# A change to a kernel

A Trainium2 kernel in raw Bass. Each change is traced through the code before it is run; then its result is given, and at the end why.

## The inputs

From the reference program:

~~~python
D_MODEL = 1024
BATCH = 1
SEQ = 256
DEPTH = 4
N_MIXERS = 3
HEAD_DIM = 64
ROT_DIM = HEAD_DIM // 4
ROPE_THETA = 500000.0
NORM_EPS = 1e-6
D_FF = 4 * D_MODEL
DIFF_HEADS = D_MODEL // (2 * HEAD_DIM)
DIFF_QK_WIDTH = DIFF_HEADS * 2 * HEAD_DIM
DIFF_V_DIM = 2 * HEAD_DIM
DIFF_IN = 2 * DIFF_QK_WIDTH + DIFF_HEADS * DIFF_V_DIM
DENSE_Q_BLOCK = 128
MOBA_HEADS = D_MODEL // HEAD_DIM
MOBA_BLOCK = 256
MOBA_TOPK = 3
MOBA_Q_CHUNK = 32
MOBA_IN = 3 * MOBA_HEADS * HEAD_DIM
SWA_HEADS = D_MODEL // HEAD_DIM
SWA_KV_HEADS = SWA_HEADS // 8
SWA_WINDOW = 128
SWA_Q_BLOCK = SWA_WINDOW
SWA_IN = (SWA_HEADS + 2 * SWA_KV_HEADS) * HEAD_DIM
N_DIFF = (DEPTH + 2) // 3
N_MOBA = (DEPTH + 1) // 3
N_SWA = DEPTH // 3
DEPTH_2 = 2
D_MIX = D_MODEL
CONV_WIDTH = D_MIX // 4
CONV_GROUPS = 4
CONV_K = 31
MLA_HEADS = 8
MLA_NOPE = 64
MLA_ROPE = 32
MLA_QK = MLA_NOPE + MLA_ROPE
MLA_V = 64
MLA_WIDTH = MLA_HEADS * MLA_V
Q_LORA = 768
KV_LORA = 256
ROPE_THETA_2 = 10000.0
Q_BLOCK = 128
def setup_inputs(seed=0):
    out = dict(first_inputs(seed))
    for name, value in second_inputs(seed + 1).items():
        if name != "x":
            out[name + "_2"] = value
    return out
def setup_inputs(seed=0):
    import zlib
    import numpy as np
    out = dict(_drawn_inputs(seed))
    spreads = {}
    factors = {'conv_b_2': 4.944,
     'conv_ln_g_2': 4.622,
     'conv_ln_b_2': 8.0,
     'conv_pw_b_2': 6.974,
     'q_norm_g_2': 8.0,
     'kv_norm_g_2': 3.597,
     'qk_q_g_2': 8.0,
     'qk_k_g_2': 8.0,
     'sg_ln_g_2': 8.0,
     'sg_ln_b_2': 8.0,
     'branch_norm_g_2': 2.853}
    for name, (base, spread) in spreads.items():
        noise = np.random.default_rng([zlib.crc32(name.encode()), seed]).standard_normal(out[name].shape)
        drawn = base * np.exp(spread * noise) if base else spread * noise
        out[name] = __import__('jax').numpy.asarray(drawn.astype(out[name].dtype))
    for name, factor in factors.items():
        out[name] = (out[name] * factor).astype(out[name].dtype)
    return out
~~~

## The kernel

This version passes the check below. Parts that the changes do not touch are left out, as marked.

~~~python
import math
from contextlib import ExitStack
import concourse.bass as bass
import numpy as np
from concourse import mybir
FP32 = mybir.dt.float32
FP32R = mybir.dt.float32r
INT32 = mybir.dt.int32
BF16 = mybir.dt.bfloat16
ALU = mybir.AluOpType
ACT = mybir.ActivationFunctionType
AXIS = mybir.AxisListType
P = 128
SEQ, D = 256, 1024
TT = SEQ // P
KT = D // P
FF = 4 * D
DEPTH, DEPTH_2 = 4, 2
HEAD = 64
# ... lines 20 to 32 left out
CW, SGW, MLAW = 256, 256, 512
# ... lines 34 to 37 left out
A0, GLU0, ZC0, CQ0, CKV0, KR0, ZM0, U0, V0, ZS0 = 0, 256, 512, 768, 1536, 1792, 1824, 2336, 2592, 2848
BLOCKS_2 = [("w_in_2", GLU0 - CW, KT, 512), ("w_in_2", CQ0 + 256, KT, 512), ("w_in_2", ZC0, KT, 512),
            ("w_in_2", CKV0, KT, KVL + ROPE2), ("w_in_2", U0, KT, 512), ("w_uq_2", 0, QL // P, 384), ("w_ukv_2", 0, KVL // P, 512),
            ("w_uq_2", 384, QL // P, 384), ("w_ukv_2", 512, KVL // P, 512), ("w_in_2", ZM0, KT, MLAW),
            ("w_in_2", ZS0, KT, SGW), ("conv_pw_w_2", 0, CW // P, CW)]
# ... lines 43 to 52 left out
ROWS_A = [("conv_w_2", DEPTH_2 * CONV_K * 2), ("conv_b_2", DEPTH_2 * 2)]
ROWS_B = [("attn_norm_g", DEPTH * KT), ("mlp_norm_g", DEPTH * KT), ("diff_subln_g", 2), ("norm_g_2", DEPTH_2 * KT),
          ("q_norm_g_2", DEPTH_2 * 6), ("kv_norm_g_2", DEPTH_2 * 2), ("branch_norm_g_2", DEPTH_2 * KT),
          ("sg_b_2", DEPTH_2 * 4), ("final_norm_g", KT), ("conv_ln_g_2", DEPTH_2 * 2),
          ("conv_ln_b_2", DEPTH_2 * 2)]
N_ROWS_A = sum(n for _, n in ROWS_A)
N_ROWS_B = sum(n for _, n in ROWS_B)
ROW_AT = {}
for _rows in (ROWS_A, ROWS_B):
    _at = 0
    for _name, _n in _rows:
        ROW_AT[_name] = _at
        _at += _n
SPREAD_2 = [("conv_pw_b_2", CW), ("sg_ln_g_2", SGW), ("sg_ln_b_2", SGW),
# ... lines 67 to 76 left out
    def one(self, k=1):
        self.n += k
        return self.sem, k
    def after(self, k=1):
        self.n += k
        return self.sem, self.n
    def now(self, back=0):
        return self.sem, self.n - back
# ... lines 85 to 108 left out
        self.vacant, self.filled, self.emptied = {}, {}, {}
# ... lines 110 to 125 left out
        self.emptied = [self.of[f"emptied{p}"] for p in range(10)]
# ... lines 127 to 130 left out
def build(nc, a, out):
    ctx = ExitStack()
    with ctx:
        def sb(name, shape, dt=FP32):
            return ctx.enter_context(nc.sbuf_tensor(name, shape, dt))
# ... lines 136 to 167 left out
        qkv = sb("qkv", [P, TT, IN_COLS])
# ... lines 169 to 174 left out
        colsB = sb("colsB", [P, N_ROWS_B])
# ... lines 176 to 178 left out
        wsg = sb("wsg", [P, DEPTH_2, 4, P])
        pos_i = sb("pos_i", [P, TT], INT32)
        pos = sb("pos", [P, TT])
        inv = sb("inv", [P, HALF])
        cos1 = sb("cos1", [P, TT, HALF])
        sin1 = sb("sin1", [P, TT, HALF])
        cs2 = sb("cs2", [P, 2, TT, HALF2])
        ang = sb("ang", [P, TT, HALF])
        turns_of = sb("turns_of", [P, TT, HALF])
        rope_tmp = sb("rope_tmp", [P, 4 * TT * 8 * HALF])
        lams = sb("lams", [P, 4])
        neglam = sb("neglam", [P, 2])
        ss = sb("ss", [P, 12])
        var = sb("var", [P, 12])
        lnv = sb("lnv", [P, 12])
        guess = sb("guess", [P, 12])
        fix = sb("fix", [P, 12])
        rstd = sb("rstd", [P, 12])
        ss16 = sb("ss16", [P, 32])
        lnv16 = sb("lnv16", [P, 32])
        guess16 = sb("guess16", [P, 32])
        fix16 = sb("fix16", [P, 32])
        var16 = sb("var16", [P, 32])
        rstd16 = sb("rstd16", [P, 32])
        mx = sb("mx", [P, 2, 2, 2])
        negm = sb("negm", [P, 2, 2, 2])
        snk = sb("snk", [P, 8, 2, 2])
        eps = sb("eps", [P, 2])
        gains_c = sb("gains_c", [P, DEPTH_2, 2])
        negr = sb("negr", [P, 16])
        floors = sb("floors", [P, HEAD_PAIRS, TT])
        sums = sb("sums", [P, 8, 2, 2])
# ... lines 211 to 216 stand in the diff
        def risen(part):
            return qkv[:, 1, part * 512:(part + 1) * 512].rearrange("p (j n) -> p j n", j=2)
        def risen_to(x, b, part):
            return x[:, b, part:part + 3:2, :]
        lamv = kfull[:, 0, 0:4 * P].rearrange("p (a n) -> p a n", a=4)
        conv_hi, conv_lo = (qkv_r[:, :, c:c + CW] for c in (GLU0, A0))
        pair = [ctx.enter_context(nc.psum_tensor(f"pair{i}", [P, 2, BANK], FP32)) for i in range(4)]
        sem_names = ["raw_loaded0", "raw_loaded1", "raw_loaded2", "hi_split", "lo_split", "block_used",
                     "filled0", "filled1", "filled2", "filled3", "filled4", "filled5", "filled6", "filled7", "filled8",
                     "filled9",
                     "emptied0", "emptied1", "emptied2", "emptied3", "emptied4", "emptied5", "emptied6", "emptied7", "emptied8",
                     "emptied9",
                     "x_loaded0", "x_loaded1", "first_loaded0", "first_loaded1", "first_loaded2", "first_loaded3", "second_loaded0", "second_loaded1", "params_loaded", "lambdas_loaded", "tables_loaded", "gains_first", "rows_loaded", "mixing_loaded", "gains_loaded", "spread_loaded",
                     "pool_step", "consts_made", "mixing_masked", "dve_step", "angles_ready", "sines_ready", "lams_summed", "lams_ready", "params_ready",
# ... lines 231 to 237 stand in the diff
        def slot(buf, s, T, w, at=0):
            return buf[:, s, at:at + T * w].rearrange("p (t n) -> p t n", t=T)
        def halves(n):
            return [slice(0, n // 2), slice(n // 2, n)]
        def first_part(i):
            n = KT * BANK // FIRST_PARTS
            return slice(i * n, (i + 1) * n)
        def block_plan():
            full, plan = KT * BANK, []
            for mixer in MIXERS:
                plan += [(halves(KT * w), 1 if mixer == "swa" else 2) for _, w in in_blocks(mixer)] + [(halves(full), 1)] * (2 + 2 * (FF // BANK))
            for _ in range(DEPTH_2):
                for group in IN_SLOT_2:
                    sizes = [BLOCKS_2[b][2] * BLOCKS_2[b][3] for b in group]
                    parts = halves(sizes[0]) if len(group) == 1 else [slice(0, sizes[0]), slice(sizes[0], sum(sizes))]
                    plan.append((parts, len(group)))
                plan += [(halves(full), 2), (halves(full), 1)]
            return plan
        def uses_before(blocks):
            uses = []
            for mixer in MIXERS:
                uses += [2] * (len(in_blocks(mixer)) + 2 + 2 * (FF // BANK))
            for _ in range(DEPTH_2):
                uses += [2 * len(group) for group in IN_SLOT_2] + [2, 2]
            return sum(uses[:blocks])
        def gain(name, layer, n=KT):
            at = ROW_AT[name] + layer * n
            return lambda kt: colsB[:, at + kt:at + kt + 1]
        def gain_latent(layer):
            q, kv = gain("q_norm_g_2", layer, 6), gain("kv_norm_g_2", layer, 2)
            return lambda kt: q(kt) if kt < 6 else kv(kt - 6)
# ... lines 269 to 273 left out
        def param2(name):
            at, n = SPREAD_AT[name]
            return spread[:, at:at + n]
        def lanes(ap, shape):
            return ap.to_broadcast(shape)
# ... lines 279 to 287 left out
        FIRST_PARTS = 4
# ... lines 289 to 470 left out
        def heads(mixer, hp, c):
            if mixer == "mla":
                return [(part[0:QK2, hp % 2, c, :], part[0:QK2, hp % 2, 2 + c, :]) for part in (qk_hi, qk_lo)]
            rows = slice(c * HEAD, (c + 1) * HEAD)
            if mixer != "swa":
                return [(part[rows, hp // 2 % 2, hp % 2, :], part[rows, hp // 2 % 2, 2 + hp % 2, :]) for part in (qk_hi, qk_lo)]
            k = hp // 4
            return [(part[rows, 0, hp % 4, :], part[rows, 1, k, :]) for part in (qk_hi, qk_lo)]
# ... lines 479 to 501 left out
        def y_tile(kt):
# ... lines 503 to 507 left out
            return lambda tt: qkv[:, tt, U0 + (kt - 6) * P:U0 + (kt - 5) * P]
        def branch(n):
            return [qkv[:, :, ZC0:ZC0 + CW], qbuf[:, :, 0:MLAW], qkv[:, :, U0:U0 + SGW]][n]
# ... lines 511 to 550 left out
        def _(act):
# ... lines 552 to 649 left out
            def exponentials(mixer, hp, done):
# ... lines 651 to 657 left out
                m.then_inc(*done)
# ... lines 659 to 822 left out
            def second(layer):
# ... lines 824 to 832 left out
                for step in scalar_steps():
# ... lines 834 to 836 left out
                    elif what == "glu":
                        act.wait_ge(*written[0])
                        act.activation(qkv[:, :, GLU0:GLU0 + CW], qkv[:, :, GLU0:GLU0 + CW], ACT.Sigmoid)\
# ... lines 840 to 851 left out
                    elif what == "shared":
                        act.wait_ge(*t["rstd_ready"].after())
                        kr = qkv[:, :, KR0:KR0 + ROPE2].unsqueeze(2)
                        act.activation(kfull[:, :, :].rearrange("p t (h d) -> p t h d", d=QK2)[:, :, :, NOPE:QK2],
                                       lanes(kr, [P, TT, H2, ROPE2]), ACT.Copy).then_inc(*t["shared_key_copied"].one())
# ... lines 857 to 860 left out
                    elif what == "conv_silu":
                        act.wait_ge(*t.filled[5].after())
                        g, b = gain("conv_ln_g_2", layer, 2), gain("conv_ln_b_2", layer, 2)
                        for ct in range(2):
                            m = act.activation(qkv[:, ct, 0:CW], pair_tile(5, ct), ACT.Silu, scale=g(ct), bias=b(ct))
                        m.then_inc(*t.emptied[5].one())
                        conv_read = t.emptied[5].now()
                        act.activation(qkv[:, :, ZC0:ZC0 + CW], qkv[:, :, ZC0:ZC0 + CW], ACT.Silu).then_inc(*t["zsilu_ready"].one())
# ... lines 869 to 883 left out
                    elif what == "gelu":
                        act.wait_ge(*written[4])
                        for c in (V0, U0):
                            act.activation(qkv[:, :, c:c + SGW], qkv[:, :, c:c + SGW], ACT.Gelu_apprx_tanh)\
                                .then_inc(*t["gelu_ready"].one())
                        act.preload_act_table_set(LOG_AND_EXP)
                    elif what == "conv_operand":
                        act.wait_ge(*conv_read)
                        act.activation(conv_hi, qkv[:, :, 0:CW], ACT.Copy).then_inc(*t["conv_hi_ready"].one())
                    elif what == "gates":
                        act.wait_ge(*written[10])
                        for c, w in ((ZS0, SGW), (ZM0, MLAW)):
# ... lines 896 to 905 left out
                    elif what == "branches":
                        act.wait_ge(*t["branches_ready"].after())
                        if n == 0:
                            sum_squares([branch(x)[:, tt, :] for x in (0, 2) for tt in range(TT)], 8,
                                        [ypad[:, ct, CONV_K - 1:] for ct in range(2)])
                            roots([(TT, CW), (TT, SGW)], 8)
# ... lines 912 to 928 left out
                if layer == DEPTH_2 - 1:
                    passed()
            def load_rows(tile_at, rows, base, sem):
                for name, n in rows:
                    v = a[name]
                    at = ROW_AT[name] - base
# ... lines 935 to 937 left out
            def late_columns(uses):
                act.wait_ge(*uses.filled["late"])
                act.activation(wsg[:, :, :, :].rearrange("p l g t -> p l (g t)"), pair[3][:, :, :], ACT.Copy)\
# ... lines 941 to 943 left out
                act.activation(colsB[:, N_FIRST:], pair[2][:, 1, 0:N_ROWS_B - N_FIRST], ACT.Copy).then_inc(*uses.empty("late_rows"))
# ... lines 945 to 954 left out
            act.activation(colsB[:, 0:N_FIRST], pair[2][:, 0, 0:N_FIRST], ACT.Copy).then_inc(*t.emptied[2].one())
# ... lines 956 to 969 left out
            for layer in range(DEPTH_2):
                second(layer)
        @block.tensor
        def _(pe):
# ... lines 974 to 1046 left out
            def accumulate(x_hi, x_lo, first, last, order, eighth=None, closing=False, operand=None, tiles=range(4), ending=False):
# ... lines 1048 to 1051 left out
                for u in some:
# ... lines 1053 to 1069 left out
                    elif ending and (n, f) == (1, 3):
                        m.then_inc(*t["last_tile"].one())
# ... lines 1072 to 1125 left out
            def score_products(mixer, hp):
                p = score_pair(mixer, hp)
                for rows, cols, keys in ((slice(P, 2 * P), slice(P, 3 * P), SEQ), (slice(0, P), slice(0, P), P)):
                    for i, j in ((0, 0), (0, 1), (1, 0)):
                        for c in range(2):
                            parts = heads(mixer, hp, c)
                            pe.matmul(pair[p][:, c, cols], parts[i][0][:, rows], parts[j][1][:, 0:keys],
# ... lines 1133 to 1368 left out
            def second(layer):
                for step in tensor_steps():
                    what, n = step[0], step[1]
                    if what == "in":
                        block_products(layer, n, step[2])
                    elif what == "conv_in":
                        free(0)
                        if layer == 0:
                            keep_busy(pair[0][:, 0, :], BUSY_CONV)
                        pe.wait_ge(*t["glu_ready"].after())
                        for ct in range(2):
                            for tt in range(TT):
                                m = pe.transpose(pair[0][:, 0, ct * SEQ + tt * P:ct * SEQ + (tt + 1) * P], conv_tile(ct)(tt),
                                                 ident[:, :])
                        m.then_inc(*t.filled[0].one())
                    elif what == "latents":
                        pe.wait_ge(*t.emptied[2].now(1))
                        pe.wait_ge(*t.emptied[3].now())
                        turn(range(0, 4), 0, latent_tile)
                        turn(range(4, 8), 1, latent_tile)
                    elif what == "conv_norm":
                        pe.wait_ge(*t["tap_added"].after(2 * CONV_K))
                        free(4)
                        conv_centred = t.emptied[4].now()
                        for ct in range(2):
                            for tt in range(TT):
                                m = pe.transpose(pair[1][:, 0, tt * CW + ct * P:tt * CW + (ct + 1) * P],
                                                 yacc[:, ct, tt * P:(tt + 1) * P], ident[:, :])
                        m.then_inc(*t.filled[4].one())
                    elif what == "conv_operand":
                        pe.wait_ge(*conv_centred)
                        turn(range(2), 5, conv_tile)
                    elif what == "pw":
# ... lines 1402 to 1408 stand in the diff
                                m = pe.matmul(pair[1][:, 1, tt * SGW + g * 64:tt * SGW + (g + 1) * 64], wsg[:, layer, g, :],
                                              qkv[:, tt, V0 + g * 64:V0 + (g + 1) * 64], start=True, stop=True)
                        m.then_inc(*t.filled[5].one())
                    elif what == "y":
                        pe.wait_ge(*t["y_ready"].after())
                        if n == 0:
                            turn(range(0, 2), 8, y_tile)
                            turn(range(2, 4), 9, y_tile)
                        else:
                            turn(range(4, 8), 0, y_tile)
                    elif what == "out":
                        if step[2] == 0:
                            turned(*((8, 9) if n == 0 else (0,)))
                        accumulate(xhi, xlo, n == 0, n == 1, BY_COLUMNS, step[2], n == 1 and layer < DEPTH_2 - 1,
                                   tiles=range(4 * n, 4 * n + 4), ending=n == 1 and layer == DEPTH_2 - 1)
                    elif what == "heads":
                        turn_head_pair(n)
                    else:
                        mix_tokens("mla", [step])
            def turn_late(uses):
                pe.wait_ge(sems["mixing_masked"], 1)
                pe.wait_ge(*uses.vacant["late"])
                for layer in range(DEPTH_2):
                    for g in range(4):
                        m = pe.transpose(pair[3][:, layer, g * P:(g + 1) * P], wsg[:, layer, g, :], ident[:, :])
                m.then_inc(*uses.fill("late"))
            def turn_late_rows(uses):
                pe.wait_ge(sems["rows_loaded"], 16 * (len(ROWS_A) + len(ROWS_B) - 1))
                pe.wait_ge(*uses.vacant["late_rows"])
                n = N_ROWS_B - N_FIRST
                pe.transpose(pair[2][:, 0, 0:N_ROWS_A], rows_taps, ident[:, :])
# ... lines 1440 to 1454 left out
            for layer in range(DEPTH_2):
# ... lines 1456 to 1458 left out
        def _(dve):
# ... lines 1460 to 1463 left out
            def chain(m):
                m.then_inc(*t["dve_step"].one())
                step()
# ... lines 1467 to 1503 left out
            def refined(dst, minus_half_x, y, factor):
                chain(dve.tensor_tensor(factor, minus_half_x, y, ALU.mult))
                chain(dve.tensor_tensor(factor, factor, y, ALU.mult))
                return dve.scalar_tensor_tensor(out=dst, in0=factor, scalar=1.5, in1=y, op0=ALU.add, op1=ALU.mult)
            def variances(widths, root=True, at=0):
# ... lines 1509 to 1511 left out
                for n, w in widths:
                    m = dve.tensor_scalar(var[:, at:at + n], ss[:, at:at + n], part / w, part * EPS, ALU.mult, ALU.add)
                    at += n
                if root:
                    chain(m)
# ... lines 1517 to 1519 left out
                else:
                    chain(m)
                    chain(dve.reciprocal(rstd[:, some], var[:, some]))
            def norm(g, add, root=True, waiting=1, launch=False, halves_apart=False):
                for n in range(2):
                    if add:
                        used(1)
                        add(n)
# ... lines 1528 to 1539 left out
            def rope(view, n, half, tables, place):
                shape = [P, TT, n, half]
                x1, x2 = view(0, half), view(half, 2 * half)
                c1, s2, c2, s1 = [lanes(table.unsqueeze(2), shape) for table in tables]
# ... lines 1544 to 1549 left out
                return dve.tensor_tensor(x2, tmp[2], tmp[3], ALU.add)
# ... lines 1551 to 1569 left out
            def row_shifts(mixer, hp):
# ... lines 1571 to 1575 left out
                if mixer == "swa":
                    dve.tensor_tensor(m, m, lanes(sinks8[:, 2 * hp:2 * hp + 2].unsqueeze(2), [P, 2, 2]), ALU.max)\
# ... lines 1578 to 1585 left out
                if mixer == "swa":
                    ins.then_inc(*t["dve_step"].one())
                    step()
                    ins = dve.tensor_tensor(snk[:, hp, :, :], negm[:, b, :, :],
                                            lanes(sinks[:, 2 * hp:2 * hp + 2].unsqueeze(2), [P, 2, 2]), ALU.add)
                ins.then_inc(*t["shift_ready"].one())
            def probs(hp, uses):
                b = hp % 2
                dve.wait_ge(*uses.emptied[f"scores{hp}"])
                chain(dve.reciprocal(rinv[:, hp, 1, :], sums[:, hp, 1, :]))
                chain(dve.scalar_tensor_tensor(out=rinv[:, hp, 0, :], in0=sums[:, hp, 0, :], scalar=neglam[:, t.lam:t.lam + 1],
                                               in1=rinv[:, hp, 1, :], op0=ALU.mult, op1=ALU.mult))
                for tt, cols in ((0, slice(0, P)), (1, slice(P, 3 * P))):
                    m = dve.scalar_tensor_tensor(out=sm[:, b, 0, cols], in0=sm[:, b, 1, cols], scalar=rinv[:, hp, 0, tt:tt + 1],
                                                 in1=sm[:, b, 0, cols], op0=ALU.mult, op1=ALU.add)
# ... lines 1601 to 1604 left out
            def normed_probs(hp):
                b = hp % 2
                chain(dve.reciprocal(rinv[:, hp, :, :], sums[:, hp, :, :]))
# ... lines 1608 to 1619 left out
            def outputs(mixer, q):
                p = outputs_at(q)
                pairs = slice(2 * q, 2 * q + 2)
                if mixer == "swa":
                    dve.wait_ge(*t["sink_ready"].after())
                    chain(dve.tensor_tensor(sums[:, pairs, :, :], sums[:, pairs, :, :], snk[:, pairs, :, :], ALU.add))
                divided_outputs(mixer, q, t.filled[p].after(), t.emptied[p].one())
            def divided_outputs(mixer, q, ready, done):
                pairs = slice(2 * q, 2 * q + 2)
                chain(dve.reciprocal(rinv[:, pairs, :, :], sums[:, pairs, :, :]))
                dve.wait_ge(*ready)
                for tt in range(TT):
                    src = pair[1][:, q % 2, :].rearrange("p (j t c d) -> p j t c d", j=2, t=TT, c=2)[:, :, tt]
                    m = dve.tensor_tensor(o_at(mixer, q)[:, tt, :].rearrange("p (j c d) -> p j c d", j=2, c=2), src,
                                          lanes(rinv[:, pairs, :, tt].unsqueeze(3), [P, 2, 2, V2]), ALU.mult)
                m.then_inc(*done)
# ... lines 1636 to 1693 left out
            def biased_results(n, done):
                c0, w = in_blocks("swa")[n]
                for tt in range(TT):
                    used(1)
                    m = dve.scalar_tensor_tensor(out=qkv[:, tt, c0:c0 + w], in0=pair[2 + n % 2][:, tt, 0:w],
                                                 scalar=rstd[:, tt:tt + 1], in1=swab[:, c0:c0 + w], op0=ALU.mult, op1=ALU.add)
                m.then_inc(*done)
            def rotated_keys():
                chain(rotate_heads(D, 2))
# ... lines 1703 to 1707 left out
            def mix_swa():
                uses, written = None, {}
                for what, n, *_ in swa_vector_steps():
# ... lines 1711 to 1733 left out
                    elif what == "outputs":
                        pairs = slice(2 * n, 2 * n + 2)
                        dve.wait_ge(*t["sink_ready"].after())
                        chain(dve.tensor_tensor(sums[:, pairs, :, :], sums[:, pairs, :, :], snk[:, pairs, :, :], ALU.add))
# ... lines 1738 to 1743 left out
            def roots16(n, w, at=0, more=EPS):
                some = slice(at, at + n)
                chain(dve.tensor_scalar(var16[:, some], ss16[:, some], -0.5 / w, -0.5 * more, ALU.mult, ALU.add))
                dve.wait_ge(*t["guess16_ready"].after())
                return refined(rstd16[:, some], var16[:, some], guess16[:, some], fix16[:, some])
            def add_out(n):
                cols = slice(n * BANK, (n + 1) * BANK)
                dve.tensor_tensor(h[:, :, cols], pair[2 + n][:, :, :], h[:, :, cols], ALU.add).then_inc(*t.emptied[2 + n].one())
            def add_mlp(n):
                cols = slice(n * BANK, (n + 1) * BANK)
                for tt in range(TT):
                    m = dve.scalar_tensor_tensor(out=h[:, tt, cols], in0=pair[2 + n][:, tt, :], scalar=rstd[:, tt:tt + 1],
                                                 in1=h[:, tt, cols], op0=ALU.mult, op1=ALU.add)
                m.then_inc(*t.emptied[2 + n].one())
            def mlp():
                def up(j):
                    if t["alo_written"].n:
                        dve.wait_ge(*t["alo_written"].now())
                    for part in range(2):
                        used(1)
                        dve.wait_ge(*t["small_copied"].after())
                        dve.tensor_tensor(rising(part), pair[part][:, :, 0:SEQ], rising(part), ALU.add)\
# ... lines 1766 to 1786 left out
            def statistics(src):
                for tt in range(TT):
                    m = dve.bn_stats(bn6[:, tt, :], src(tt))
                chain(m)
# ... lines 1791 to 1793 left out
            def normalize(src, dst, centred):
                dve.wait_ge(*t["var_ready"].now())
                chain(dve.tensor_scalar(var[:, 6:6 + TT], bn2[:, :, 1], EPS, -0.5, ALU.add, ALU.mult))
                dve.wait_ge(*t["guess_ready"].after())
                some = slice(6, 6 + TT)
                chain(refined(rstd[:, some], var[:, some], guess[:, some], fix[:, some]))
# ... lines 1800 to 1802 left out
            def convolve(layer, taps):
                at = layer * CONV_K * 2
                for k in taps:
                    for half in range(2):
                        w, y = colsA[:, at + 2 * k + half:at + 2 * k + half + 1], ypad[:, half, k:k + SEQ]
                        if k == 0:
                            bias = ROW_AT["conv_b_2"] + 2 * layer + half
                            m = dve.tensor_scalar(yacc[:, half, :], y, w, colsA[:, bias:bias + 1], ALU.mult, ALU.add)
                        else:
                            dve.wait_ge(*t["tap_added"].now(1))
                            m = dve.scalar_tensor_tensor(out=yacc[:, half, :], in0=y, scalar=w, in1=yacc[:, half, :],
                                                         op0=ALU.mult, op1=ALU.add)
# ... lines 1815 to 1818 left out
            def sum_heads(n, g):
# ... lines 1820 to 1822 left out
                dve.tensor_reduce(ss16[:, at:at + 8], squares, AXIS.X, ALU.add).then_inc(*t["sum16_ready"].one())
# ... lines 1824 to 1827 left out
            def prepare(n, g):
                at, x = 16 * n + 8 * g, heads_of(n, g)
                dve.wait_ge(*t["sum16_ready"].now())
                if n == 0:
                    chain(roots16(8, 1, at, QK2 * EPS))
                    chain(dve.tensor_scalar(negr[:, at:at + 8], rstd16[:, at:at + 8], -1.0, None, ALU.mult))
                    return
                chain(roots16(8, QK2, at))
                r = rstd16[:, at:at + 8].rearrange("p (t h) -> p t h", t=TT).unsqueeze(3)
                dve.tensor_tensor(x, x, lanes(r, [P, TT, H2 // 2, QK2]), ALU.mult).then_inc(*t["k_ready"].one())
# ... lines 1838 to 1847 left out
            def conv_turned(tt):
                return pair[1][:, 0, tt * CW:(tt + 1) * CW]
            def mixing_values(tt):
                return qkv[:, tt, V0:V0 + SGW]
# ... lines 1852 to 1857 left out
            def second(layer):
# ... lines 1859 to 1864 left out
                if layer == 0:
                    chain(dve.memset(ypad[:, :, 0:CONV_K - 1], 0.0))
                for what, n, *rest in vector_steps():
# ... lines 1868 to 1870 left out
                    elif what == "glu":
                        dve.wait_ge(*t["sig_ready"].after())
                        dve.tensor_tensor(qkv[:, :, A0:A0 + CW], qkv[:, :, A0:A0 + CW], qkv[:, :, GLU0:GLU0 + CW], ALU.mult)\
# ... lines 1874 to 1886 left out
                    elif what == "conv_norm":
                        normalize(conv_turned, qkv[:, :, 0:CW], t.emptied[4])
# ... lines 1889 to 1892 left out
                        sum_heads(n, rest[0])
                    elif what == "prep":
                        prepare(n, rest[0])
                    elif what == "heads":
                        heads_lo(layer, n)
                    elif what == "conv_operand":
                        t.filled[5].n += 1
                        t.emptied[5].n += 1
                        dve.wait_ge(*t["conv_hi_ready"].after())
                        dve.tensor_tensor(conv_lo, qkv[:, :, 0:CW], conv_hi.bitcast(FP32), ALU.subtract).then_inc(*t["conv_lo_ready"].one())
                    elif what == "pw":
                        used()
                        for tt in range(TT):
                            m = dve.tensor_tensor(yacc[:, tt, :], pair[3][:, tt, 0:CW], param2("conv_pw_b_2"), ALU.add)
                        m.then_inc(*t.emptied[3].one())
                        pw_done = t.emptied[3].now()
                    elif what == "branch_mla":
                        for q in range(2):
                            dve.wait_ge(*t.emptied[outputs_at(q)].now())
                        dve.wait_ge(*t["zsilu_ready"].now())
                        dve.tensor_tensor(qbuf[:, :, 0:MLAW], qbuf[:, :, 0:MLAW], qkv[:, :, ZM0:ZM0 + MLAW], ALU.mult)\
                            .then_inc(*t["branches_ready"].one())
                    elif what == "branch_gates":
                        dve.wait_ge(*pw_done)
                        dve.wait_ge(*t["zsilu_ready"].after(3))
                        chain(dve.tensor_tensor(qkv[:, :, ZC0:ZC0 + CW], qkv[:, :, ZC0:ZC0 + CW], yacc[:, :, :], ALU.mult))
                        dve.tensor_tensor(qkv[:, :, U0:U0 + SGW], qkv[:, :, U0:U0 + SGW], qkv[:, :, ZS0:ZS0 + SGW], ALU.mult)\
                            .then_inc(*t["branches_ready"].one())
                    elif what == "v_stats":
                        dve.wait_ge(*t["gelu_ready"].after(2))
                        statistics(mixing_values)
                    elif what == "v_norm":
# ... lines 1925 to 1938 stand in the diff
                            for tt in range(TT):
                                at = (8 if n == 0 else 2) + 2 * i + tt
                                m = dve.tensor_scalar(branch(x)[:, tt, :], branch(x)[:, tt, :], rstd[:, at:at + 1], None, ALU.mult)
                        m.then_inc(*t["y_ready"].one())
                    elif what == "y":
                        g = gain_branch(layer)
                        if n == 0:
                            turn_split(range(0, 2), 8, g)
                            turn_split(range(2, 4), 9, g)
                        else:
                            turn_split(range(4, 8), 0, g)
                    elif what == "out_results":
                        passed()
                    elif what == "split":
                        split((n,))
                    else:
                        mix_tokens("mla", [(what, n, *rest)])
            t.filled[2].n += 1
            dve.wait_ge(*t.emptied[2].after())
            def late_parameters(uses):
                dve.wait_ge(sems["tables_loaded"], 16 * TABLES)
                dve.tensor_scalar(sinks8[:, :], sinks[:, :], 1.0 / SCALE["swa"], None, ALU.mult).then_inc(*t["dve_step"].one())
                dve.wait_ge(*uses.emptied["late_rows"])
                own, of_final = (slice(ROW_AT[name], ROW_AT[name] + KT) for name in ("norm_g_2", "final_norm_g"))
                dve.tensor_tensor(colsB[:, own], colsB[:, own], colsB[:, of_final], ALU.mult).then_inc(*t["params_ready"].one())
                for i, init in enumerate(LAMBDA_INIT.values()):
                    at = ROW_AT["diff_subln_g"] + i
                    dve.tensor_scalar(subg[:, i:i + 1], colsB[:, at:at + 1], 1.0 - init, None, ALU.mult)\
                        .then_inc(*t["params_ready"].one())
            def sum_lambdas():
                dve.wait_ge(sems["lambdas_loaded"], 16 * len(LAMBDAS))
                for n in range(2):
                    m = dve.tensor_tensor(lamv[:, 2 * n, :], lamv[:, 2 * n, :], lamv[:, 2 * n + 1, :], ALU.mult)
                chain(m)
                for n in range(2):
                    m = dve.tensor_reduce(lams[:, 2 * n:2 * n + 2], lamv[:, 2 * n, :].rearrange("p (s d) -> p s d", d=HEAD),
                                          AXIS.X, ALU.add)
                m.then_inc(*t["lams_summed"].one())
            def angles():
                dve.wait_ge(sems["params_loaded"], 16 * PARAMS)
                chain(dve.tensor_copy(pos[:, :], pos_i[:, :]))
                for tt in range(TT):
                    m = dve.tensor_scalar(ang[:, tt, :], inv[:, :], pos[:, tt:tt + 1], None, ALU.mult)
                chain(m)
                chain(dve.tensor_scalar(turns_of[:, :, :], ang[:, :, :], 1.0 / (2 * math.pi), ROUND, ALU.mult, ALU.add))
                chain(dve.tensor_scalar(turns_of[:, :, :], turns_of[:, :, :], -ROUND, None, ALU.add))
                for part in TURN_PARTS:
                    chain(dve.scalar_tensor_tensor(out=ang[:, :, :], in0=turns_of[:, :, :], scalar=-part, in1=ang[:, :, :],
                                                   op0=ALU.mult, op1=ALU.add))
                chain(dve.tensor_scalar(cos1[:, :, :], ang[:, :, :], math.pi / 2, None, ALU.add))
                chain(dve.tensor_scalar(turns_of[:, :, :], cos1[:, :, :], math.pi, -2 * math.pi, ALU.is_gt, ALU.mult))
                chain(dve.tensor_tensor(cos1[:, :, :], cos1[:, :, :], turns_of[:, :, :], ALU.add))
                dve.tensor_scalar(sin1[:, :, :], ang[:, :, :], PI_BELOW, -PI_BELOW, ALU.min, ALU.max).then_inc(*t["dve_step"].one())
                dve.tensor_scalar(cos1[:, :, :], cos1[:, :, :], PI_BELOW, -PI_BELOW, ALU.min, ALU.max).then_inc(*t["angles_ready"].one())
            def lambdas():
                dve.wait_ge(*t["lams_ready"].after())
                chain(dve.tensor_tensor(neglam[:, :], lams[:, 2:4], lams[:, 0:2], ALU.subtract))
                for n, layer in enumerate(LAMBDA_INIT):
                    dve.tensor_scalar(neglam[:, n:n + 1], neglam[:, n:n + 1], -LAMBDA_INIT[layer], None, ALU.add)\
# ... lines 1998 to 2013 left out
            for layer in range(DEPTH_2):
# ... lines 2015 to 2017 left out
            dve.wait_ge(*t["last_tile"].after())
            for tt in range(TT):
                if tt == TT - 1:
                    used(1)
                m = dve.tensor_tensor(h[:, tt, BANK:D], pair[3][:, tt, :], h[:, tt, BANK:D], ALU.add)
                if tt < TT - 1:
                    m.then_inc(*t["last_added"].one())
            m.then_inc(*t.emptied[3].one())
        @block.sync
        def _(sp):
# ... lines 2028 to 2051 left out
            def first_loads(w_in):
                rows, kts = D // FIRST_PARTS, KT // FIRST_PARTS
                for i in range(FIRST_PARTS):
                    for half, c0 in enumerate(in_columns(0)):
                        sp.dma_start(slot(raw, 0, KT, BANK)[:, i * kts:(i + 1) * kts, half * 256:(half + 1) * 256],
                                     tiles(w_in[i * rows:(i + 1) * rows, c0:c0 + 256])).then_inc(*t[f"first_loaded{i}"].one(16))
                t.block += 1
            def second_loads(w_in):
                sp.wait_ge(sems["first_loaded1"], 32)
                rows, kts = D // 2, KT // 2
                for i in range(2):
                    for half, c0 in enumerate(in_columns(1)):
                        sp.dma_start(slot(raw, 1, KT, BANK)[:, i * kts:(i + 1) * kts, half * 256:(half + 1) * 256],
                                     tiles(w_in[i * rows:(i + 1) * rows, c0:c0 + 256])).then_inc(*t[f"second_loaded{i}"].one(16))
# ... lines 2066 to 2101 left out
            for layer in range(DEPTH_2):
# ... lines 2103 to 2105 left out
                load([tiles(w_out[0:CW, :]), tiles(w_out[CW + MLAW:D, :])], 4, D)
                load(tiles(w_out[CW:CW + MLAW, :]), 4, D)
            sp.wait_ge(sems["emptied2"], emptied_by_layer[-1][2])
            sp.dma_start(out[0][:, 0:BANK].rearrange("(t p) n -> p t n", p=P), h[:, :, 0:BANK]).then_inc(*t["stored"].one(16))
            for tt in range(TT):
                if tt < TT - 1:
                    sp.wait_ge(*t["last_added"].after())
                else:
                    sp.wait_ge(sems["emptied3"], emptied_by_layer[-1][3])
                sp.dma_start(out[0][tt * P:(tt + 1) * P, BANK:D], h[:, tt, BANK:D]).then_inc(*t["stored"].one(16))
            sp.wait_ge(*t["stored"].now())
        @block.gpsimd
        def _(pool):
            t = tallies()
            pool.memset(ident[:, :], 0.0).then_inc(*t["pool_step"].one())
            pool.memset(ident_b[:, :], 0.0).then_inc(*t["pool_step"].one())
            pool.memset(causal[:, :], 0.0).then_inc(*t["pool_step"].one())
            pool.memset(band[:, :], 0.0).then_inc(*t["pool_step"].one())
            pool.memset(eps[:, 1:2], QK2 * EPS).then_inc(*t["pool_step"].one())
            pool.memset(gains_c[:, :, :], 1.0).then_inc(*t["pool_step"].one())
            pool.memset(eps[:, 0:1], EPS).then_inc(*t["consts_made"].one())
            pool.wait_ge(*t["pool_step"].now())
            pool.affine_select(out=ident[:, :], in_=ident[:, :], compare_op=ALU.not_equal, fill=1.0, base=0,
                               pattern=[[-1, P]], channel_multiplier=1).then_inc(*t["consts_made"].one())
            pool.affine_select(out=ident_b[:, :], in_=ident_b[:, :], compare_op=ALU.not_equal, fill=1.0, base=0,
                               pattern=[[-1, P]], channel_multiplier=1).then_inc(*t["consts_made"].one())
            for m in (causal, band):
                for at in (0, 2 * P):
                    pool.affine_select(out=m[:, at:at + P], in_=m[:, at:at + P], compare_op=ALU.is_ge, fill=NEG, base=0,
                                       pattern=[[-1, P]], channel_multiplier=1).then_inc(*t["consts_made"].one())
            pool.affine_select(out=band[:, P:2 * P], in_=band[:, P:2 * P], compare_op=ALU.is_gt, fill=NEG, base=0,
                               pattern=[[1, P]], channel_multiplier=-1).then_inc(*t["consts_made"].one())
            pool.dma_start(pos_i[:, :], a["positions"][0].rearrange("(t p) -> p t", p=P),
                           allow_slow_non_contiguous=True).then_inc(*t["params_loaded"].one(16))
            pool.dma_start(inv[:, :], a["inv_freq"].partition_broadcast(P)).then_inc(*t["params_loaded"].one(16))
            pool.wait_ge(sems[f"first_loaded{FIRST_PARTS - 1}"], 32)
            for n, key in enumerate(LAMBDAS):
                pool.dma_start(lamv[:, n, :], a[key].rearrange("s d -> (s d)").partition_broadcast(P))\
                    .then_inc(*t["lambdas_loaded"].one(16))
            pool.wait_ge(sems["raw_loaded2"], 32)
            for layer in range(DEPTH_2):
                pool.dma_start(wsg[:, layer, :, :], a["sg_w_2"][layer].rearrange("g t s -> t g s"))\
                    .then_inc(*t["mixing_loaded"].one(16))
# ... lines 2149 to 2155 stand in the diff
                pool.dma_start(cs2[:, n, :, :], a[key].rearrange("(t p) n -> p t n", p=P)).then_inc(*t["tables_loaded"].one(16))
            for n, key in enumerate(["qk_q_g_2", "qk_k_g_2"]):
                pool.dma_start(gains_c[0:NOPE, :, n], a[key][:, 0:NOPE].rearrange("l d -> d l"),
                               allow_slow_non_contiguous=True).then_inc(*t["tables_loaded"].one(16))
            pool.wait_ge(sems["block_used"], 2 * sum(len(in_blocks(m)) + 2 + 2 * (FF // BANK) for m in MIXERS[:3]))
            pool.dma_start(fing, a["final_norm_g"].partition_broadcast(P)).then_inc(*t["gains_loaded"].one(16))
            for layer in range(DEPTH_2):
                if layer == 0:
                    pool.wait_ge(sems["h_ready"], TT)
                else:
                    for p in (2, 3):
                        pool.wait_ge(sems[f"emptied{p}"], emptied_by_layer[layer - 1][p])
                for name, _ in SPREAD_2:
                    pool.dma_start(param2(name), a[name][layer].partition_broadcast(P)).then_inc(*t["spread_loaded"].one(16))
                pool.wait_ge(*t["tables_loaded"].now())
                pool.wait_ge(*t["spread_loaded"].now())
                for which, name in enumerate(["qk_q_g_2", "qk_k_g_2"]):
                    for i, (table, part) in enumerate(((0, 0), (1, 1), (0, 1), (1, 0))):
# ... lines 2174 to 2186 stand in the diff
        "conv_pw_w_2", "conv_pw_b_2", "q_norm_g_2", "w_uq_2", "kv_norm_g_2", "w_ukv_2", "qk_q_g_2", "qk_k_g_2", "sg_ln_g_2",
        "sg_ln_b_2", "sg_w_2", "sg_b_2", "branch_norm_g_2", "w_out_2"]
def _tables():
    f = np.float32
    inv1 = f(ROPE_THETA) ** (-np.arange(0, 2 * HALF, 2, dtype=f) / f(2 * HALF))
    inv2 = f(10000.0) ** (-np.arange(HALF2, dtype=f) / f(HALF2))
    angle = np.arange(SEQ, dtype=f)[:, None] * inv2[None, :].astype(f)
    return {"inv_freq": inv1.astype(f), "cos_2": np.cos(angle).astype(f), "sin_2": np.sin(angle).astype(f)}
def kernel(**inputs):
    import concourse.bacc as _bacc
    from concourse.bass_utils import run_bass_kernel_spmd as _run
    nc = _bacc.Bacc("TRN2", target_bir_lowering=False, num_devices=1)
    arrays, args = {}, {}
    for name, v in [(n, inputs[n]) for n in _INS] + list(_tables().items()):
        v = np.ascontiguousarray(v)
        arrays[f"in_{name}"] = v
        args[name] = nc.dram_tensor(f"in_{name}", v.shape, mybir.dt.from_np(v.dtype), kind="ExternalInput").ap()
    result = nc.dram_tensor("result", (1, SEQ, D), FP32, kind="ExternalOutput").ap()
    build(nc, args, result)
    r = _run(nc, [arrays], core_ids=[0])
    return r.results[0]["result"]
~~~

## The check

Each version is built for the chip and then run in the instruction-level simulator with its race detector on. The run must end, and the outputs must be finite and agree with the reference within bounds. A version can fail by a data race, a semaphore race, a deadlock, NaN or inf, wrong values, a read of memory that it has not written, or a refusal by the build. The simulator fills memory that was never written with NaN and refuses most reads of bytes that still belong to an earlier tile. The race detector takes semaphore waits and drains, with what follows from them, as order. Queue order serves between TensorE's matmuls and transposes, except in the row-tile case below; on another engine it does not order a compute instruction's write after an earlier compute instruction's read, whatever the distance. It also counts as data races, when nothing orders them, two engines on one PSUM bank and 32-partition quadrant, reads included; two matmuls from different row tiles of one tiling mode into one bank and quadrant; and two Pool instructions in which different Q7 cores both read or both write the same 16 partitions, the cores being counted from each operand's start partition. A wait on an engine's compute instruction covers its earlier compute instructions. Most reads of SBUF or PSUM bytes last written under another tensor's name are refused, padding included.

## Change 1, to the kernel above

~~~diff
--- before.py
+++ after.py
@@ -211,6 +211,8 @@
         rinv = sb("rinv", [P, 8, 2, 2])
         bn6 = sb("bn6", [P, TT, 6])
         bn2 = sb("bn2", [P, TT, 2])
+        wsum = sb("wsum", [P, DEPTH_2 * 4])
+        shifted = sb("shifted", [P, TT, SGW])
         flat_sm, flat_pT = (x[:, :, :, :].rearrange("p a b c -> p (a b c)") for x in (sm, pT))
         def rising(part):
             return qkv[:, 0, part * 512:(part + 1) * 512].rearrange("p (j n) -> p j n", j=2)
@@ -231,7 +233,7 @@
                      "xhi_written", "bank_split", "squares_summed", "var_ready", "log_taken", "guess_ready", "rstd_ready", "sum16_ready", "guess16_ready",
                      "small_copied", "squared", "ahi_written", "alo_written", "roped", "heads_hi", "shift_ready", "sink_ready", "floors_ready", "outputs_squared", "p_ready", "rstd16_ready", "h_ready",
                      "sig_ready", "glu_ready", "channels_ready", "tap_added", "rope_tables", "gains_turned", "shared_key_copied", "heads_squared", "conv_hi_ready", "conv_lo_ready", "zsilu_ready", "q_ready", "k_ready", "k_turned", "gelu_ready",
-                     "v_centred", "vln_ready", "branches_ready", "y_ready", "last_tile", "last_added", "stored"]
+                     "v_centred", "u_scaled", "branches_ready", "y_ready", "last_tile", "last_added", "stored"]
         sems = {n: ctx.enter_context(nc.semaphore(n)) for n in sem_names}
         def tallies():
             return Tallies(sems)
@@ -1402,7 +1404,7 @@
                         pe.wait_ge(*t["conv_lo_ready"].after())
                         block_products(layer, PW_BLOCK, None)
                     elif what == "sgu_mix":
-                        pe.wait_ge(*t["vln_ready"].after())
+                        pe.wait_ge(*t["v_centred"].after())
                         free(5)
                         for tt in range(TT):
                             for g in range(4):
@@ -1925,14 +1927,12 @@
                         normalize(mixing_values, qkv[:, :, V0:V0 + SGW], t["v_centred"])
                     elif what == "sgu_gate":
                         dve.wait_ge(*t.filled[5].after())
-                        for g in range(4):
-                            u = qkv[:, :, U0 + g * 64:U0 + (g + 1) * 64]
-                            at = ROW_AT["sg_b_2"] + layer * 4 + g
-                            mixed = pair[1][:, 1, :].rearrange("p (t n) -> p t n", t=TT)[:, :, g * 64:(g + 1) * 64]
-                            m = dve.scalar_tensor_tensor(out=u, in0=mixed, scalar=colsB[:, at:at + 1], in1=u,
-                                                         op0=ALU.add, op1=ALU.mult)
-                        m.then_inc(*t.emptied[5].one())
+                        dve.wait_ge(*t["u_scaled"].after())
+                        u = qkv[:, :, U0:U0 + SGW]
+                        mixed = pair[1][:, 1, :].rearrange("p (t n) -> p t n", t=TT)
+                        dve.tensor_tensor(u, mixed, u, ALU.mult).then_inc(*t.emptied[5].one())
                         dve.wait_ge(*t.emptied[5].now())
+                        chain(dve.tensor_tensor(u, u, shifted[:, :, :], ALU.add))
                     elif what == "branches":
                         variances([(TT, CW), (TT, SGW)] if n == 0 else [(TT, MLAW)], at=8 if n == 0 else 2)
                         for i, x in enumerate((0, 2) if n == 0 else (1,)):
@@ -2149,7 +2149,17 @@
             pool.wait_ge(*t["mixing_loaded"].now())
             pool.affine_select(out=wsg[:, :, :, :].rearrange("p l g s -> p (l g) s"),
                                in_=wsg[:, :, :, :].rearrange("p l g s -> p (l g) s"), compare_op=ALU.is_ge, fill=0.0, base=0,
-                               pattern=[[0, DEPTH_2 * 4], [-1, P]], channel_multiplier=1).then_inc(*t["mixing_masked"].one())
+                               pattern=[[0, DEPTH_2 * 4], [-1, P]], channel_multiplier=1).then_inc(*t["pool_step"].one())
+            pool.wait_ge(*t["pool_step"].now())
+            rows = wsg[:, :, :, :].rearrange("p l g s -> p (l g) s")
+            folded = shifted[:, :, :].rearrange("p t (a n) -> p (t a) n", n=64)
+            pool.tensor_tensor(folded, rows[:, :, 0:64], rows[:, :, 64:P], ALU.add).then_inc(*t["mixing_masked"].one())
+            pool.wait_ge(*t["mixing_masked"].now())
+            for n in (32, 16, 8, 4, 2):
+                pool.tensor_tensor(folded[:, :, 0:n], folded[:, :, 0:n], folded[:, :, n:2 * n], ALU.add).then_inc(*t["pool_step"].one())
+                pool.wait_ge(*t["pool_step"].now())
+            pool.tensor_tensor(wsum[:, :].unsqueeze(2), folded[:, :, 0:1], folded[:, :, 1:2], ALU.add).then_inc(*t["pool_step"].one())
+            pool.wait_ge(*t["pool_step"].now())
             pool.dma_start(sinks[:, :], a["swa_sinks"][0].partition_broadcast(P)).then_inc(*t["tables_loaded"].one(16))
             pool.dma_start(swab[:, :], a["swa_b_in"][0].partition_broadcast(P)).then_inc(*t["tables_loaded"].one(16))
             for n, key in enumerate(["cos_2", "sin_2"]):
@@ -2174,13 +2184,21 @@
                         g = param2(name)[:, NOPE + part * HALF2:NOPE + (part + 1) * HALF2]
                         pool.tensor_tensor(cs2g[:, which, i, :, :], cs2[:, table, :, :], lanes(g.unsqueeze(1), [P, TT, HALF2]), ALU.mult)\
                             .then_inc(*t["rope_tables"].one())
-                def gain_and_bias(x, gain_name, bias_name, done):
-                    pool.tensor_tensor(x, x, lanes(param2(gain_name).unsqueeze(1), [P, TT, CW]), ALU.mult)\
-                        .then_inc(*t["pool_step"].one())
-                    pool.wait_ge(*t["pool_step"].now())
-                    pool.tensor_tensor(x, x, lanes(param2(bias_name).unsqueeze(1), [P, TT, CW]), ALU.add).then_inc(*done.one())
-                pool.wait_ge(*t["v_centred"].after())
-                gain_and_bias(qkv[:, :, V0:V0 + SGW], "sg_ln_g_2", "sg_ln_b_2", t["vln_ready"])
+                shift, gain2 = param2("sg_ln_b_2"), param2("sg_ln_g_2")
+                at = ROW_AT["sg_b_2"] + layer * 4
+                four = shift.rearrange("p (g n) -> p g n", g=4)
+                pool.tensor_tensor(four, four, lanes(wsum[:, layer * 4:layer * 4 + 4].unsqueeze(2), [P, 4, 64]), ALU.mult)\
+                    .then_inc(*t["pool_step"].one())
+                pool.wait_ge(*t["pool_step"].now())
+                pool.tensor_tensor(four, four, lanes(colsB[:, at:at + 4].unsqueeze(2), [P, 4, 64]), ALU.add)\
+                    .then_inc(*t["pool_step"].one())
+                pool.wait_ge(*t["pool_step"].now())
+                u = qkv[:, :, U0:U0 + SGW]
+                pool.wait_ge(*t["gelu_ready"].after(2))
+                pool.tensor_tensor(shifted[:, :, :], u, lanes(shift.unsqueeze(1), [P, TT, SGW]), ALU.mult)\
+                    .then_inc(*t["pool_step"].one())
+                pool.wait_ge(*t["pool_step"].now())
+                pool.tensor_tensor(u, u, lanes(gain2.unsqueeze(1), [P, TT, SGW]), ALU.mult).then_inc(*t["u_scaled"].one())
 _INS = ["x", "positions", "attn_norm_g", "mlp_norm_g", "diff_w_in", "diff_w_out", "diff_lam_q1", "diff_lam_k1", "diff_lam_q2",
         "diff_lam_k2", "diff_subln_g", "moba_w_in", "moba_w_out", "swa_w_in", "swa_b_in", "swa_sinks", "swa_w_out",
         "mlp_w_up", "mlp_w_down", "final_norm_g", "norm_g_2", "w_in_2", "conv_w_2", "conv_b_2", "conv_ln_g_2", "conv_ln_b_2",
~~~

### Trace

1. Hunks in order.
 - Two new SBUF tensors: `wsum` [P, 8] (32 bytes per partition) and `shifted` [P, 2, 256] (2048 bytes).
 - Semaphore `vln_ready` is replaced by `u_scaled`.
 - PE `sgu_mix` waits on `v_centred`, where it had waited on `vln_ready`.
 - DVE `sgu_gate` waits on `u_scaled`, then does one multiply from pair 1 bank 1 into U0, then adds `shifted`.
 - The Pool mask now increments `pool_step`; a fold tree over `wsg` through `shifted` into `wsum` follows, and its first add raises `mixing_masked`.
 - The per-layer Pool work on V0 is removed. In its place Pool edits `sg_ln_b_2` in `spread`, writes `shifted`, and scales U0.

2. Algebra. Before, the mix was sum over s of W[t,s]·(v[s,d]·g[d] + b[d]), plus sg_b[t], all times u. This equals u·g[d]·mix[t,d] + u·(b[d]·sum_s W[t,s] + sg_b[t]). The new code computes exactly `shift*wsum + colsB`, then `u*shift` into `shifted`, `u*gain2` into U0, `mixed*u`, and `u + shifted`. Does `shifted` take the unscaled u? Yes: the `shifted` product is waited on through `pool_step` before the in-place scaling.

3. Is `wsum` on the right partitions? `wsg` is loaded as `"g t s -> t g s"`, so its partition is t and its free axis is s. The mask keeps p − s ≥ 0. Summing the free axis gives W's row sum at partition t. PE later transposes `wsg` and ACT copies it back, so as lhsT its output partition is t again. `colsB` at `sg_b_2` was used as a per-partition scalar on the same outputs by the removed lines. Both terms lie on partition t, for both tt. Column `layer*4+g` agrees with the `(l g)` row order.

4. The fold by hand. `folded` is `shifted` seen as [P, 8, 64]; (t, a) has strides 256 and 64, and 4·64 = 256, so the merge is regular. First add: `rows[:, :, 0:64] + rows[:, :, 64:P]` fills all 64 columns. n = 32 leaves 32 partial sums; n = 8 leaves 8; n = 2 leaves columns 0 and 1. The last add puts column 0 + column 1 into `wsum[:, :].unsqueeze(2)`, shape [P, 8, 1]. All 128 masked values are counted once. Each input of the later adds has been written under the name `shifted` before it is read.

5. Pool self-order. The Trainium skill's GPSIMD page says consecutive Pool instructions are no barrier between cores, and the check takes no queue order as order on Pool, so each dependent pair needs a wait or an explicit drain. The affine_select is followed by a `pool_step` wait; the first add by a `mixing_masked` wait at 1; every later add by a `pool_step` wait. Tree outputs overlap only in0, at identical addresses; in1 is disjoint at `n:2*n`. All operands begin at partition 0, so core shares agree.

6. Could the earlier `wsg` readers run too soon, or ACT overwrite `wsg` under the fold? PE waits `sems["mixing_masked"], 1`, raised once by the only fold instruction that reads `wsg`. That instruction follows the mask. PE's last transpose carries `uses.fill("late")`, and ACT's copy into `wsg` comes after it. The remaining adds touch only `shifted` and `wsum`. No race.

7. Does Pool have an order after the writes of `colsB`? ACT writes `colsB[:, N_FIRST:]` and raises `uses.empty("late_rows")`; DVE waits for it in `late_parameters`, long before the second half. Pool waits `block_used` for three mixers' worth of blocks and then `h_ready` at TT. The incrementing lines of `h_ready` are left out. Independently, Pool also waits `gelu_ready` only after the `colsB` read, so that one cannot serve. `block_used` covers work of all of `MIXERS[:3]`; reuse of pair 2 in that work must come after the ACT copy out of pair 2, which is what `emptied` exists for. The order stands on those waits as far as printed.

8. `spread` across layers. Layer 0: Pool waits `spread_loaded.now()`, then edits `four` twice with waits between. In layer 1 the DMA rewrites `sg_ln_b_2` and `sg_ln_g_2`. The shift reads were waited on by Pool. Is the last read of `gain2`, in the `u_scaled` instruction, ordered before that DMA? DVE waits `u_scaled` before the gate; the gate leads to branches, `y_ready`, PE output and the emptying of pairs 2 and 3, and Pool waits `emptied_by_layer[0]` for both before the DMA. Ordered. The fresh DMA also undoes the in-place edit for layer 1.

9. U0 ownership. ACT's Gelu runs V0 then U0 and increments `gelu_ready` twice per layer. Pool waits 2, then 4, from its own tally; DVE's v_stats uses the same counts. Thus U0 is final when Pool reads it. DVE between v_stats and the gate works on V0 in the printed lines. DVE's gate waits `u_scaled` at 1, then 2, matching one increment per layer. The wait covers the earlier `shifted` write as well.

10. V0 and PE. `normalize(..., t["v_centred"])` was previously counted by Pool with `.after()`, one per layer; PE now does the same, 1 then 2. Pool no longer writes V0, so DVE is the last writer. PE's `free(5)` is unchanged, and a later overwrite of V0 follows `filled[5]`.

11. DVE gate. `mixed` is pair 1 bank 1 as [P, 2, 256] = 512 fp32, the whole bank that PE filled at `tt*SGW + g*64`. One input is PSUM, one SBUF, satisfying the PSUM page's limit of one PSUM tensor input. The old code also released the bank here; `emptied[5]` is raised by the multiply, which is the only PSUM reader. DVE waits it before the add, and `chain` waits the add before `branch_gates` reads U0. The add reads two SBUF operands, both starting at partition 0, so the quadrant hazard does not arise.

12. `shifted` reuse: Pool's fold use finished with waits. DVE's layer-0 read is chained before the branches and so before the emptied counts Pool awaits in layer 1. No WAR is open.

13. Deadlock? Pool in layer 0 needs h_ready, the loads and the gelu; DVE needs `u_scaled` only at the gate. ACT's gelu waits on `written[4]`, which needs nothing from `u_scaled` in that layer. The early fold waits only on Pool's own work. `rope_tables` still precedes the new waits. No cycle appears.

14. Build. Pool touches SBUF only; broadcasts use `lanes` on in1 with matching shapes [P, 4, 64] and [P, 2, 256]. No printed line still names `vln_ready`. SBUF grows by 2080 bytes; the total cannot be formed since most allocations are left out, so space remains the unseen risk.

15. Weighing. The identity holds, and every new RAW and WAR has a wait. The riskiest new access is Pool's in-place scaling of U0 against DVE's gate, closed by `dve.wait_ge(*t["u_scaled"].after())`; next is the `colsB` read, ordered by Pool's late start. A pass is forecast, with unseen SBUF space as the chief doubt.

Verdict before the run: it passes the check (chance of passing: 82 in 100).

### Result

The version passed the check.

## Why change 1 passed

A near version failed with a data race:

~~~text
RaceCondition: Single-core race (core 0)
READ(wsum) without proper synchronization with prior op WRITE(wsum) which is Pool instruction #35, but this READ is only synchronized with Pool instructions through #34.
Prior Instruction I-13349 :  PL TensorTensor wait:S[pool_step]>=12 out=[dt.float32@wsum_set:[[8, 128], [1, 8]]] in=[dt.float32@shifted_set:[[512, 128], [64, 8]], dt.float32@shifted_set+1:[[512, 128], [64, 8]]] op=AluOpType.add  update:S[pool_step]++1
[cut]
~~~

From that version to this one:

~~~diff
--- before.py
+++ after.py
@@ -2160,4 +2160,5 @@
                 pool.wait_ge(*t["pool_step"].now())
             pool.tensor_tensor(wsum[:, :].unsqueeze(2), folded[:, :, 0:1], folded[:, :, 1:2], ALU.add).then_inc(*t["pool_step"].one())
+            pool.wait_ge(*t["pool_step"].now())
             pool.dma_start(sinks[:, :], a["swa_sinks"][0].partition_broadcast(P)).then_inc(*t["tables_loaded"].one(16))
             pool.dma_start(swab[:, :], a["swa_b_in"][0].partition_broadcast(P)).then_inc(*t["tables_loaded"].one(16))
~~~

The easiest place to break was a Pool-to-Pool dependency over `wsum`. The last fold add writes `wsum`. Much later on the same engine, the per-layer code reads it in `lanes(wsum[:, layer * 4:layer * 4 + 4].unsqueeze(2), [P, 4, 64])`.

The line that holds is `pool.wait_ge(*t["pool_step"].now())` directly after the `wsum` add. The near version lacked only that line. Its message names the pair: the `wsum` write is Pool instruction #35, and the read is synchronized only through #34.

The printed count agrees. Six memsets, the mask and five tree adds bring `pool_step` to 12, which is the wait on the message's instruction; its own increment makes 13. Without the added wait, no Pool wait before the read asks for 13, since the waits between are on other semaphores.

The deciding rule, that queue order does not serve on Pool, comes from the check and the message. The Trainium skill's GPSIMD page says consecutive Pool instructions are no barrier between cores, but its measured stale read concerns partitions a different core wrote. Here both operands start at partition 0, so each core reads what it wrote; harm on the chip from that omission is doubtful and not run.

The algebra is exact: gain, shift and row sum are only regrouped.

The trace in hindsight. The forecast was right. Step 5 decided it: "every later add by a `pool_step` wait" includes the wait after the `wsum` add. It did not follow `wsum` to its per-layer reader, and step 15 named the U0 scaling as riskiest, so the line that the near run isolates was covered but not singled out.

Recounted: 32 + 2048 = 2080 bytes, 512 fp32 in the bank, `gelu_ready` at 2 and 4, `u_scaled` at 1 and 2.

Step 7 rested on left-out lines for `h_ready` and on a guess about what `block_used` implies; step 10 relied on the unprinted end of `normalize`; step 14 could not form the space total. The pass settles these for the check: space suffices, and no race on `colsB` or V0 was reported.

To carry over. When a Pool instruction is added whose output a later Pool instruction reads, find a wait or an explicit drain that covers the producer before that reader, however far away it is. Waits on DMA or other semaphores in between need not cover it.
